# Sample-side retention work: PSUM bank of the turned head outputs, and the order of state updates and the current-token product on the Vector engine

A Trainium2 kernel in raw Bass, reviewed for correctness before it was run.

## The reference

~~~python
import math
import jax, jax.numpy as jnp
from jax import lax
import numpy as np
D_MODEL = 1024
BATCH = 1
SEQ = 256
DEPTH = 2
DEC_BATCH = 8
DEC_SEQ = 1
PAST_LEN = 2048
PAGE_SIZE = 128
N_RET_LAYERS = (DEPTH + 1) // 2
N_HG_LAYERS = DEPTH // 2
RET_HEADS = 4
RET_DK = D_MODEL // RET_HEADS
RET_DV = 2 * D_MODEL // RET_HEADS
RET_QK = RET_HEADS * RET_DK
RET_V = RET_HEADS * RET_DV
HG_EXPAND = 128
HG_HEADS = D_MODEL // HG_EXPAND
HG_DK = HG_EXPAND
HG_DV = D_MODEL // HG_HEADS
HG_W = HG_HEADS * HG_DK
D_FF = 2816
N_EXPERTS = 8
TOP_K = 2
D_FF_EXPERT = 3584
CHUNK = 64
ROPE_THETA = 10000.0
NORM_EPS = 1e-6
GN_EPS = 1e-5
kernel_name = "retnet_hgrn2_hybrid_moe_step"
F32 = jnp.float32
def rmsnorm(x, g, eps=NORM_EPS):
    xf = x.astype(F32)
    y = xf * lax.rsqrt(jnp.mean(xf * xf, axis=-1, keepdims=True) + eps)
    return (y * g.astype(F32)).astype(x.dtype)
def rotary(x, pos):
    half = x.shape[-1] // 2
    inv = jnp.power(ROPE_THETA, -jnp.arange(half, dtype=F32) / half)
    ang = pos[:, None] * inv[None, :]
    cos = jnp.cos(ang)[None, :, None, :]
    sin = jnp.sin(ang)[None, :, None, :]
    x1, x2 = x[..., :half], x[..., half:]
    return jnp.concatenate([x1 * cos - x2 * sin, x2 * cos + x1 * sin], axis=-1)
def to_chunks(a, c):
    b, l = a.shape[0], a.shape[1]
    return jnp.moveaxis(a.reshape(b, l // c, c, *a.shape[2:]), 1, 0)
def from_chunks(a):
    a = jnp.moveaxis(a, 0, 1)
    return a.reshape(a.shape[0], a.shape[1] * a.shape[2], *a.shape[3:])
def retention_scan(q, k, v, s0):
    l, h = q.shape[1], q.shape[2]
    c = math.gcd(l, CHUNK)
    log_gamma = jnp.log1p(-jnp.exp2(-5.0 - jnp.arange(h, dtype=F32)))
    t = jnp.arange(c, dtype=F32)
    rel = t[:, None] - t[None, :]
    causal = rel >= 0
    decay_mask = jnp.where(causal[None], jnp.exp(jnp.where(causal, rel, 0.0)[None] * log_gamma[:, None, None]), 0.0)
    decay_in = jnp.exp((t + 1.0)[:, None] * log_gamma[None, :])
    decay_out = jnp.exp((c - 1.0 - t)[:, None] * log_gamma[None, :])
    decay_chunk = jnp.exp(c * log_gamma)
    def step(s, xs):
        qc, kc, vc = xs
        scores = jnp.einsum('bthd,bshd->bhts', qc, kc) * decay_mask[None]
        o = jnp.einsum('bhts,bshe->bthe', scores, vc) + jnp.einsum('bthd,bhde->bthe', qc * decay_in[None, :, :, None], s)
        s_new = s * decay_chunk[None, :, None, None] + jnp.einsum('bshd,bshe->bhde', kc * decay_out[None, :, :, None], vc)
        return s_new, o
    s_fin, o = lax.scan(step, s0, (to_chunks(q, c), to_chunks(k, c), to_chunks(v, c)))
    return from_chunks(o), s_fin
def hgrn_scan(q, k, logf, i, s0):
    l = q.shape[1]
    c = math.gcd(l, CHUNK)
    tri = jnp.tril(jnp.ones((c, c), dtype=bool))
    def step(s, xs):
        qc, kc, gc, ic = xs
        b = jnp.cumsum(gc, axis=1)
        diff = b[:, :, None] - b[:, None, :]
        w = jnp.exp(jnp.where(tri[None, :, :, None, None], diff, -jnp.inf))
        a = jnp.einsum('bthd,btshd->bhts', qc, w * kc[:, None])
        o = jnp.einsum('bhts,bshe->bthe', a, ic) + jnp.einsum('bthd,bhde->bthe', qc * jnp.exp(b), s)
        b_last = b[:, -1]
        s_new = s * jnp.exp(b_last)[..., None] + jnp.einsum('bshd,bshe->bhde', kc * jnp.exp(b_last[:, None] - b), ic)
        return s_new, o
    xs = (to_chunks(q, c), to_chunks(k, c), to_chunks(logf, c), to_chunks(i, c))
    s_fin, o = lax.scan(step, s0, xs)
    return from_chunks(o), s_fin
def retention_mixer(h, w_in, gn_g, w_out, s0, pos):
    bsz, l, _ = h.shape
    proj = h @ w_in
    q, k, v, g = jnp.split(proj, [RET_QK, 2 * RET_QK, 2 * RET_QK + RET_V], axis=-1)
    q = rotary(q.reshape(bsz, l, RET_HEADS, RET_DK).astype(F32), pos)
    k = rotary(k.reshape(bsz, l, RET_HEADS, RET_DK).astype(F32), pos) * (RET_DK ** -0.5)
    v = v.reshape(bsz, l, RET_HEADS, RET_DV).astype(F32)
    o, s = retention_scan(q, k, v, s0.astype(F32))
    mu = jnp.mean(o, axis=-1, keepdims=True)
    var = jnp.mean(jnp.square(o - mu), axis=-1, keepdims=True)
    on = (o - mu) * lax.rsqrt(var + GN_EPS) * gn_g.astype(F32).reshape(RET_HEADS, RET_DV)
    o = (jax.nn.silu(g.astype(F32)) * on.reshape(bsz, l, RET_V)).astype(h.dtype)
    return o @ w_out, s
def hgrn_mixer(h, w_in, lb, norm_g, w_out, s0):
    bsz, l, _ = h.shape
    proj = h @ w_in
    q, f, i, g = jnp.split(proj, 4, axis=-1)
    q = jax.nn.silu(q.astype(F32)).reshape(bsz, l, HG_HEADS, HG_DK)
    forget = lb[None, None, :] + (1.0 - lb[None, None, :]) * jax.nn.sigmoid(f.astype(F32))
    k = (1.0 - forget).reshape(bsz, l, HG_HEADS, HG_DK)
    logf = jnp.log(forget).reshape(bsz, l, HG_HEADS, HG_DK)
    i = i.astype(F32).reshape(bsz, l, HG_HEADS, HG_DV)
    o, s = hgrn_scan(q, k, logf, i, s0.astype(F32))
    on = o * lax.rsqrt(jnp.mean(o * o, axis=-1, keepdims=True) + NORM_EPS) * norm_g.astype(F32).reshape(HG_HEADS, HG_DV)
    o = (jax.nn.silu(g.astype(F32)) * on.reshape(bsz, l, HG_HEADS * HG_DV)).astype(h.dtype)
    return o @ w_out, s
def swiglu(h, wg, wu, wd):
    return (jax.nn.silu(h @ wg) * (h @ wu)) @ wd
def moe_swiglu(h, router, wg, wu, wd):
    probs = jax.nn.softmax((h @ router).astype(F32), axis=-1)
    vals, idx = lax.top_k(probs, TOP_K)
    vals = vals / jnp.sum(vals, axis=-1, keepdims=True)
    combine = jnp.sum(jax.nn.one_hot(idx, N_EXPERTS, dtype=F32) * vals[..., None], axis=-2)
    out = jnp.zeros(h.shape, F32)
    for e in range(N_EXPERTS):
        out = out + combine[..., e:e + 1] * swiglu(h, wg[e], wu[e], wd[e]).astype(F32)
    return out.astype(h.dtype)
def trunk(x, ret_states, hg_states, pos, state_dtype,
          norm_mix_g, norm_ffn_g, final_norm_g, ret_w_in, ret_gn_g, ret_w_out,
          hg_w_in, hg_lb_param, hg_norm_g, hg_w_out, ffn_w_gate, ffn_w_up, ffn_w_down,
          moe_router, moe_w_gate, moe_w_up, moe_w_down):
    p = jax.nn.softmax(hg_lb_param.astype(F32), axis=0)
    lbs = jnp.cumsum(p, axis=0) - p[0:1]
    new_ret, new_hg = [], []
    for layer in range(DEPTH):
        j = layer // 2
        h = rmsnorm(x, norm_mix_g[layer])
        if layer % 2 == 0:
            out, s = retention_mixer(h, ret_w_in[j], ret_gn_g[j], ret_w_out[j], ret_states[j], pos)
            new_ret.append(s.astype(state_dtype))
        else:
            out, s = hgrn_mixer(h, hg_w_in[j], lbs[layer], hg_norm_g[j], hg_w_out[j], hg_states[j])
            new_hg.append(s.astype(state_dtype))
        x = x + out
        h = rmsnorm(x, norm_ffn_g[layer])
        if layer % 2 == 0:
            x = x + swiglu(h, ffn_w_gate[j], ffn_w_up[j], ffn_w_down[j])
        else:
            x = x + moe_swiglu(h, moe_router[j], moe_w_gate[j], moe_w_up[j], moe_w_down[j])
    return rmsnorm(x, final_norm_g), jnp.stack(new_ret), jnp.stack(new_hg)
def setup_inputs(seed: int = 0) -> dict:
    key = jax.random.key(seed)
    ks = jax.random.split(key, 24)
    nrm = lambda k, shape, s: jax.random.normal(k, shape, F32) * s
    d = D_MODEL
    return {
        "x_prompt": nrm(ks[0], (BATCH, SEQ, d), 1.0),
        "x_sample": nrm(ks[1], (DEC_BATCH, DEC_SEQ, d), 1.0),
        "state_retention": nrm(ks[2], (N_RET_LAYERS, DEC_BATCH, RET_HEADS, RET_DK, RET_DV), 0.1),
        "state_hgrn": nrm(ks[3], (N_HG_LAYERS, DEC_BATCH, HG_HEADS, HG_DK, HG_DV), 0.5),
        "norm_mix_g": 1.0 + nrm(ks[4], (DEPTH, d), 0.02),
        "norm_ffn_g": 1.0 + nrm(ks[5], (DEPTH, d), 0.02),
        "final_norm_g": 1.0 + nrm(ks[6], (d,), 0.02),
        "ret_w_in": nrm(ks[7], (N_RET_LAYERS, d, 2 * RET_QK + 2 * RET_V), d ** -0.5),
        "ret_gn_g": 1.0 + nrm(ks[8], (N_RET_LAYERS, RET_V), 0.02),
        "ret_w_out": nrm(ks[9], (N_RET_LAYERS, RET_V, d), RET_V ** -0.5),
        "hg_w_in": nrm(ks[10], (N_HG_LAYERS, d, 4 * HG_W), d ** -0.5),
        "hg_lb_param": 1.0 + nrm(ks[11], (DEPTH, HG_W), 0.1),
        "hg_norm_g": 1.0 + nrm(ks[12], (N_HG_LAYERS, HG_HEADS * HG_DV), 0.02),
        "hg_w_out": nrm(ks[13], (N_HG_LAYERS, HG_HEADS * HG_DV, d), (HG_HEADS * HG_DV) ** -0.5),
        "ffn_w_gate": nrm(ks[14], (N_RET_LAYERS, d, D_FF), d ** -0.5),
        "ffn_w_up": nrm(ks[15], (N_RET_LAYERS, d, D_FF), d ** -0.5),
        "ffn_w_down": nrm(ks[16], (N_RET_LAYERS, D_FF, d), D_FF ** -0.5),
        "moe_router": nrm(ks[17], (N_HG_LAYERS, d, N_EXPERTS), d ** -0.5),
        "moe_w_gate": nrm(ks[18], (N_HG_LAYERS, N_EXPERTS, d, D_FF_EXPERT), d ** -0.5),
        "moe_w_up": nrm(ks[19], (N_HG_LAYERS, N_EXPERTS, d, D_FF_EXPERT), d ** -0.5),
        "moe_w_down": nrm(ks[20], (N_HG_LAYERS, N_EXPERTS, D_FF_EXPERT, d), D_FF_EXPERT ** -0.5),
    }
def reference(x_prompt, x_sample, state_retention, state_hgrn, norm_mix_g, norm_ffn_g, final_norm_g,
              ret_w_in, ret_gn_g, ret_w_out, hg_w_in, hg_lb_param, hg_norm_g, hg_w_out,
              ffn_w_gate, ffn_w_up, ffn_w_down, moe_router, moe_w_gate, moe_w_up, moe_w_down):
    weights = (norm_mix_g, norm_ffn_g, final_norm_g, ret_w_in, ret_gn_g, ret_w_out,
               hg_w_in, hg_lb_param, hg_norm_g, hg_w_out, ffn_w_gate, ffn_w_up, ffn_w_down,
               moe_router, moe_w_gate, moe_w_up, moe_w_down)
    bp, lp = x_prompt.shape[0], x_prompt.shape[1]
    ls = x_sample.shape[1]
    ret0 = jnp.zeros((N_RET_LAYERS, bp, RET_HEADS, RET_DK, RET_DV), F32)
    hg0 = jnp.zeros((N_HG_LAYERS, bp, HG_HEADS, HG_DK, HG_DV), F32)
    pos_p = jnp.arange(lp, dtype=F32)
    y_prompt, ret_p, hg_p = trunk(x_prompt, ret0, hg0, pos_p, x_prompt.dtype, *weights)
    pos_s = PAST_LEN + jnp.arange(ls, dtype=F32)
    y_sample, ret_s, hg_s = trunk(x_sample, state_retention, state_hgrn, pos_s, state_retention.dtype, *weights)
    return (y_prompt, y_sample, ret_p, ret_s, hg_p, hg_s)
_drawn_inputs = setup_inputs
def setup_inputs(seed=0):
    import zlib
    import numpy as np
    out = dict(_drawn_inputs(seed))
    spreads = {}
    factors = {}
    for name, (base, spread) in spreads.items():
        noise = np.random.default_rng([zlib.crc32(name.encode()), seed]).standard_normal(out[name].shape)
        drawn = base * np.exp(spread * noise) if base else spread * noise
        out[name] = __import__('jax').numpy.asarray(drawn.astype(out[name].dtype))
    for name, factor in factors.items():
        out[name] = (out[name] * factor).astype(out[name].dtype)
    return out
~~~

## The kernel before

This version passed the check below.

Parts that the change does not touch are left out, as marked.

~~~python
from contextlib import ExitStack
import numpy as np
import concourse.bass as bass
from concourse import mybir
ALU = mybir.AluOpType
ACT = mybir.ActivationFunctionType
F32 = mybir.dt.float32
F32R = mybir.dt.float32r
I32 = mybir.dt.int32
U32 = mybir.dt.uint32
AX = mybir.AxisListType
P = 128
D = 1024
KD = D // P
NP_ = 256
NS = 8
NT = NP_ + NS
PAST = 2048
RH, RDK, RDV = 4, 256, 512
HH = 8
FF = 2816
FT = FF // P
NE, FE = 8, 3584
C = 96
ROUNDS = -(-NT // C)
YROWS = -(-(ROUNDS * NE + 2) * C // P) * P
NEPS, GEPS = 1e-6, 1e-5
PIECE = 4096
RING = 7
DRING = 3
N_SLOT = 3
HI_SLOT = 4
MOE_SLOT = (0, 3, 5, 6, 1, 2, 4, RING)
MRING = len(MOE_SLOT)
FPL = 4
UNITS = 6
ZERO_PARTS = 10
TG = C // 32
HALF = FE // 2
GW = HALF // 4
HB = HALF // P
EXPERT = tuple((kind, h, z) for h in range(2) for kind in ("g", "u") for z in range(4)) + \
    tuple(("d", h, z) for h in range(2) for z in range(4))
EP = len(EXPERT)
GROUP_PIECES = 4
CONST = {}
_at = 0
for _n, _w in (("ident", P), ("mean_d", P), ("eps", 2),
               ("cos", NT), ("sin", NT), ("dmask", RH * 256), ("dout", 2 * RH), ("osel", NS), ("room", 96), ("ones", P), ("col_gn", 64), ("col_hg", 64), ("hsel", NS), ("work", 4 * NT),
               ("ltri", P), ("slot", C), ("exp8", 8), ("valid", 3), ("row_room", NP_), ("lvl", 7 * P), ("place", 1)):
    CONST[_n] = (_at, _at + _w)
    _at += _w
NCONST = _at
FIRST = CONST["cos"][0]
def constants():
# ... lines 56 to 61 left out
    inv = np.power(f(10000.0), -np.arange(half, dtype=f) / f(half)).astype(f)
    pos = np.concatenate([np.arange(NP_), PAST + np.zeros(NS)]).astype(f)
    ang = (pos[None, :] * inv[:, None]).astype(f)
    put("cos", np.cos(ang))
# ... lines 66 to 75 left out
    for st in range(2):
        for h in range(RH):
            do[:, st, h] = np.exp((NP_ - 1 - st * P - np.arange(P)) * lg[h]) * scale
    put("dout", do.astype(f))
    sel = np.zeros((P, NS), f)
# ... lines 81 to 107 left out
GAMMA = [float(np.float32(1.0 - 2.0 ** (-5 - h))) for h in range(RH)]
GAIN = (0, 16, 8)
GAIN3 = 24
VEC = {"mix": 0, "ffn": 16, "gn": 32, "hgn": 48, "lb": 56}
NVEC = 72
QK_TILES = [[2 * h, 2 * h + 1, 8 + 2 * h, 9 + 2 * h] for h in range(RH)]
PAIRS = NS * RH // 2
PAIR_TILE = [8 + 12 * p // 5 for p in range(PAIRS)]
TURN_TILE = [PAIR_TILE[4 * h + 3] + 2 for h in range(RH)]
NORM_TILE = {}
# ... lines 118 to 120 left out
SCALED_TILE = {28: 0, 34: 1, 42: 2}
GATES = {10: (8, 9), 11: (10,), 12: (11,), 9: ()}
NORM_BANK = {("mup", 0): 4, ("mu", 2): 4, ("var", 2): 4, ("mup", 3): 4, ("vap", 3): 4, ("mu", 3): 6, ("var", 3): 6}
def norms_after(t, *kinds):
    return [(kind, h) for kind, h in NORM_TILE if NORM_TILE[(kind, h)] == t and kind in kinds]
def pairs_after(t):
    return [p for p in range(PAIRS) if PAIR_TILE[p] == t]
def turns_after(t):
    return [h for h in range(RH) if TURN_TILE[h] == t]
HG_STEP = tuple(range(10))
HG_CROSS, HG_STATE = 8, 9
HG_TILE = [("hi", i) for i in range(8)] + [("hg", i) for i in range(8)]
HUNITS = 3
def products_after(t):
    return [p for p in range(len(HG_STEP)) if HG_STEP[p] == t]
def fills():
    order = []
    add = order.append
    for j in range(4):
        add((("xt", j), 4 + j))
    add((("xt", 4), 0))
    add((("xt", 5), 1))
    add((("xt", 6), 3))
    add((("ms", 0), 7))
    n = 0
    def tile(kind, i):
        nonlocal n
        add(((kind, i), n % 4))
        n += 1
    m = 0
    def ret_tile(kind, i):
        nonlocal m
        add(((kind, i), m % 3))
        m += 1
    def retention_fills(t):
        h, j = min(t // 8, RH), t % 8 if t < 8 * RH else t - 8 * RH
        ret_tile(*(("qk", QK_TILES[h][j]) if h < RH and j < 4 else ("v", 4 * h + j - 4) if h < RH else ("g", j)))
        if h and j == 0:
            add((("vtr", 4 * h - 1), 4))
            add((("sc", h - 1), 5))
        if h and j == 1:
            add((("kdt", h - 1), 4))
        if h and j in (2, 3):
            add((("o", h - 1, j - 2), 7 - j))
        if h and j == 4:
            add((("st", h - 1, 0), 5))
            add((("st", h - 1, 1), 4))
        if h < RH and j > 4:
            add((("vtr", 4 * h + j - 5), 4))
        if h < RH and j == 7:
            add((("kq", h), 5))
        for p in pairs_after(t):
            if p % 4 == 0:
                add((("orow", p // 4), 3))
            for u in (2 * p, 2 * p + 1):
                add((("vb", u), 6 + u % 2))
        for g in turns_after(t):
            add((("sot", g), 5))
        for name in norms_after(t, "mup", "mu", "vap", "var"):
            add((name, NORM_BANK.get(name, 5)))
    for t in range(8 * RH + 16):
        retention_fills(t)
    for kind in ("mup", "mu", "vap", "var"):
        add(((kind, RH - 1), NORM_BANK[(kind, RH - 1)]))
    for i in range(8):
        tile("wo", i)
    add((("ms", 1), 7))
    for i in range(FT):
        tile("fg", i)
        tile("fu", i)
    for i in range(8):
        tile("fd", i)
    add((("ms", 2), 7))
    for i in range(8):
        tile("hf", i)
    for i in range(8):
        tile("hq", i)
    for t in range(16):
        add((HG_TILE[t], t % 2))
        if 1 <= t <= 9:
            add((("itr", t - 1), (t - 1) % 2))
        if t == 10:
            for j in range(2):
                add((("srow", j), 3 - j))
        if 1 <= t <= 8:
            add((("ib", 0, t - 1), 3))
            add((("ib", 1, t - 1), 2))
        for p in products_after(t):
            for j in range(2 if p == HG_CROSS else 4):
                add(((("kt", j) if p == HG_STATE else ("cr", j) if p == HG_CROSS else ("lv", p, j)), 4 + j))
        if t == 12:
            for j in range(4):
                add((("ho", j), 4 + j))
        if t == 13:
            for j in range(2):
                add((("hs", j), 2 + j))
            add((("hvar", 0), 4))
    for h in range(HH):
        add((("hrs", h), (5, 6, 7, 4, 2, 3)[h % 6]))
    assert n % 4 == 0
    for i in range(8):
        add((("hw", i), i % 3))
        if i == 0:
# ... lines 224 to 237 left out
def hybrid_step(nc, ins, outs):
    FILL, BANKS = fills()
    with ExitStack() as ctx:
        def sb(name, shape, dt=F32, scope=ctx):
            return scope.enter_context(nc.sbuf_tensor(name, shape, dt))
        def sem(name):
            return ctx.enter_context(nc.semaphore(name))
# ... lines 245 to 279 left out
        ps = ctx.enter_context(nc.psum_tensor("ps", [P, 8, 512], F32))
# ... lines 281 to 317 left out
        gT = part(arena, 4224, 16, NT)
        oT = part(arena, 8448, 16, NT)
        rot = part(arena, 12672, 4, NT)
        o_sq = cc("work").rearrange("p (e t) -> p e t", e=4)
# ... lines 322 to 330 left out
        ksmp = part(small, 0, 8, 8)
        v_smp = part(small, 160, 16, NS)
        kq_smp = part(small, 288, 2, NS)
        h_hi = part(h_parts, 0, KD, NT)
# ... lines 335 to 349 left out
        itmp = part(arena, 13568, 2, NT)
        q_dec = part(ring, scratch, 8, NP_)
        span = [hf[:, :, 0:NP_]]
        for l in range(1, 8):
            span.append(part(ring, scratch + 4096 - (4096 >> l), 8, NP_ >> l))
        hs_out = part(ring, scratch, 8, P)
        hunit = [part(ring, a, NS, P) for a in (scratch + 4096, scratch + 5120, spare)]
# ... lines 357 to 382 left out
        RB = frees_at
# ... lines 384 to 423 left out
        y_scr = nc.dram_tensor("y_scr", (YROWS, D), F32)
# ... lines 425 to 551 left out
        HG_ORDER = (1, 0, 2, 3)
# ... lines 553 to 558 left out
        NDENSE = len(dense)
        LAST_READ = {0: ("hg", 7), 1: ("hw", 3), 2: ("hw", 7), N_SLOT: ("hg", 7), HI_SLOT: ("hw", 7)}
# ... lines 561 to 593 left out
        NB = len(blocks)
        DEPTH = {"wo": 16, "fd": FT}
        LAST_BLOCK = {}
# ... lines 597 to 637 left out
        X_AT = 12
        POS_BANK = 6
# ... lines 640 to 726 left out
        def _(pool):
# ... lines 728 to 737 left out
            for u in range(UNITS):
                load_state(u)
            for p_ in range(PAIRS):
                for u in (2 * p_, 2 * p_ + 1):
                    b, h = unit_of(u)
                    freed(pool, ("vb", u))
                    pool.dma_start(ret_out[b, h], unit[:, u % UNITS, :].rearrange("p (k e) -> p k e", k=2))\
                        .then_inc(unit_out[u % UNITS], 16)
                for u in (2 * p_ + 4, 2 * p_ + 5):
                    if UNITS <= u < NS * RH:
                        load_state(u)
            for h in range(UNITS):
                pool.wait_ge(unit_out[h], 16 * len(range(h, NS * RH, UNITS)))
            pool.wait_ge(s_store, 16 * RH)
            filled(pool, ("sot", RH - 1))
            pool.wait_ge(scaled_ok, RH)
            nc.gpsimd.memset(hq_pad, 0.0).then_inc(hq_zero, 1)
# ... lines 755 to 764 left out
            for c in range(ZERO_PARTS):
                consumed(pool, LAST_BLOCK[("fgu", c)])
                w = YROWS // P // ZERO_PARTS
                pool.dma_start(by_tile[:, w * c:w * c + w, :], zeros.to_broadcast([P, w, D])).then_inc(zero_stored, 16)
            for h in range(HH):
                freed(pool, ("ib", 1, h))
# ... lines 771 to 799 left out
        def _(act):
            A = nc.scalar
# ... lines 802 to 822 left out
            def high_part(n):
# ... lines 824 to 829 left out
                A.copy(block_hi(n), block_raw(n)).then_inc(fw_hi_ok, 1)
            def ahead(name):
                for n in blocks_of(name):
                    if n + FPL < NB:
# ... lines 834 to 837 left out
            def norm_square(h):
                freed(act, ("mu", h))
                A.activation(o_sq, oT[:, 4 * h:4 * h + 4, :], ACT.Square).then_inc(sq_ok, 1)
            def norm_root(h):
                filled(act, ("var", h))
# ... lines 843 to 845 left out
            def head_high(h):
                A.copy(o_hi[:, 4 * h:4 * h + 4, :], oT[:, 4 * h:4 * h + 4, :]).then_inc(o_hi_ok, 1)
            act.wait_ge(pad_zero, 1)
            A.activation(table_mark[:, 0:1], ring[:, spare:spare + 1], ACT.Sqrt)
# ... lines 850 to 868 left out
            for t in range(8 * RH + 16):
# ... lines 870 to 872 left out
                if h < RH and j < 4:
                    ahead(("qk", QK_TILES[h][j]))
                elif h < RH:
                    i = 4 * h + j - 4
                    ahead(("v", i))
                else:
                    ahead(("g", j))
                    freed(act, ("g", j))
                    A.activation(gT[:, j, :], gT[:, j, :], ACT.Silu).then_inc(g_silu, 1)
# ... lines 882 to 891 left out
                if h and j in (2, 3):
                    z = j - 2
                    filled(act, ("o", g, z))
                    frees(A.copy(oT[:, 4 * g + 2 * z:4 * g + 2 * z + 2, 0:NP_],
                                 bank(("o", g, z)).rearrange("p (a t) -> p a t", a=2)), ("o", g, z))
                if h and j == 4:
# ... lines 898 to 903 left out
                for p_ in pairs_after(t):
                    hd = p_ // 4
                    if p_ % 4 == 3:
                        filled(act, ("orow", hd))
                        if hd:
                            filled(act, ("sot", hd - 1))
                        frees(A.copy(o_rows, bank(("orow", hd))), ("orow", hd))
                    else:
                        act.wait_ge(unit_pe, 3 * hd + p_ % 4 + 1)
                    for u in (2 * p_, 2 * p_ + 1):
                        S = unit[:, u % UNITS, :]
# ... lines 915 to 969 left out
            for h in range(HH):
                ahead(("hf", h))
                if h == 0:
                    root(2)
# ... lines 974 to 997 left out
            for h in range(HH):
                ahead(("hq", h))
                freed(act, ("hq", h))
                A.activation(hq[:, h, :], hq[:, h, :], ACT.Silu).then_inc(q_ok, 1)
            for t in range(16):
# ... lines 1003 to 1013 left out
                if t == 11:
                    for j in range(2):
                        filled(act, ("srow", j))
                        frees(A.copy(oH[:, 4 * j:4 * j + 4, NP_:NT].rearrange("p h (r c) -> p h c r", c=4),
                                     bank(("srow", j)).rearrange("p (h c r) -> p h c r", h=4, c=4)[:, :, :, 0:2]), ("srow", j))
                ahead((kind, i))
                if kind == "hg":
                    freed(act, (kind, i))
                    A.activation(hgt[:, i, :], hgt[:, i, :], ACT.Silu).then_inc(hgate_ok, 1)
                if t < HH:
                    act.wait_ge(hu_in[t % HUNITS], 16 * (t // HUNITS + 1))
                    for b in range(NS):
                        S = hunit[t % HUNITS][:, b, :]
                        d = A.activation(S, S, ACT.Copy, scale=fsmp[:, t, b:b + 1])
                    d.then_inc(hu_decayed, 1)
                if t == 12:
                    for j in range(4):
                        filled(act, ("ho", j))
                        frees(A.copy(oH[:, 2 * j:2 * j + 2, 0:NP_], bank(("ho", j)).rearrange("p (a t) -> p a t", a=2)),
                              ("ho", j))
                    for j in range(2):
# ... lines 1035 to 1064 left out
            for i in range(8):
                ahead(("hw", i))
            x_squares(0)
            act.wait_ge(x_pad_ok, 1)
# ... lines 1069 to 1124 left out
        def _(dve):
            V = nc.vector
# ... lines 1127 to 1137 left out
            filled(dve, ("xt", 4))
            frees(V.tensor_copy(xT[:, :, NP_:NT], bank(("xt", 4))[:, 0:64].rearrange("p (a t) -> p a t", a=8)),
                  ("xt", 4))
            filled(dve, ("xt", 5))
# ... lines 1142 to 1168 left out
            def low_part(n):
                dve.wait_ge(fw_hi_ok, n + 1)
                V.tensor_tensor(block_lo(n), block_raw(n), block_hi(n).bitcast(F32), ALU.subtract).then_inc(fw_lo_ok, 1)
            def ahead(name):
                for n in blocks_of(name):
                    if n + FPL < NB:
# ... lines 1175 to 1205 left out
            def update(u):
# ... lines 1207 to 1210 left out
                for k in range(2):
                    S = unit[:, j, 512 * k:512 * k + 512]
# ... lines 1213 to 1215 left out
            def pad_q(h):
                dve.wait_ge(qk_ready, rotated[0])
                if h == 0:
                    dve.wait_ge(pad_zero, 2)
                if h >= 2:
                    filled(dve, ("orow", h - 2))
                for k in range(2):
                    i = V.tensor_scalar(q_pad[:, h % 2, 8 * k:8 * k + 8, 0].rearrange("p (c r) -> p c r", c=2),
                                        qT[:, 2 * h + k, NP_:NT].rearrange("p (r c) -> p c r", c=2), GAMMA[h], None,
                                        ALU.mult)
                i.then_inc(q_pad_ok, 1)
            def o_head(h):
                return oT[:, 4 * h:4 * h + 4, :]
            def gate(j):
                dve.wait_ge(g_silu, j + 1)
                gain = vec[:, VEC["gn"] + j:VEC["gn"] + j + 1]
                if j < 4 * RH - 4:
                    i = V.scalar_tensor_tensor(out=oT[:, j, :], in0=oT[:, j, :], scalar=gain, in1=gT[:, j, :],
                                               op0=ALU.mult, op1=ALU.mult)
                else:
                    i = V.tensor_scalar(gT[:, j, :], gT[:, j, :], gain, None, ALU.mult)
                if j % 4 == 3:
                    i.then_inc(gated_ok, 1)
            def turned(h):
                filled(dve, ("sot", h))
                freed(dve, ("kq", h))
                o = oT[:, 4 * h:4 * h + 4, NP_:NT]
                frees(V.tensor_tensor(o, o, bank(("sot", h))[:, 0:32].rearrange("p (a b) -> p a b", a=4), ALU.add),
                      ("sot", h))
            def centred(h):
                filled(dve, ("mu", h))
                frees(V.tensor_tensor(o_head(h), o_head(h), bank(("mu", h))[:, 0:NT].unsqueeze(1).to_broadcast([P, 4, NT]),
                                      ALU.subtract), ("mu", h))
            def normalized(h):
                freed(dve, ("var", h))
                link(V.reciprocal(group_std, group_std))
                V.tensor_tensor(o_head(h), o_head(h), group_std.unsqueeze(1).to_broadcast([P, 4, NT]), ALU.mult)\
                    .then_inc(scaled_ok, 1)
            def head_low(h):
                dve.wait_ge(o_hi_ok, h + 1)
                V.tensor_tensor(o_lo[:, 4 * h:4 * h + 4, :], o_head(h), o_hi[:, 4 * h:4 * h + 4, :].bitcast(F32),
                                ALU.subtract).then_inc(o_ok, 1)
            rotated = [0]
            for t in range(8 * RH + 16):
                h, j = min(t // 8, RH), t % 8 if t < 8 * RH else t - 8 * RH
                g = h - 1
                if t == 1:
                    row_scale(0)
                    dve.wait_ge(s_rot, 16)
                    for tab in (cos, sin):
                        i = V.tensor_tensor(tab, tab, rstd[:, :], ALU.mult)
                    link(i)
                if h < RH and j in (1, 3):
                    rotate(h + 4 * (j // 2))
                    if j == 1:
                        pad_q(h)
                    else:
                        dve.wait_ge(qk_ready, 2 * (h + 1))
                        link(V.tensor_scalar(ksmp[:, 2 * h:2 * h + 2, :], kT[:, 2 * h:2 * h + 2, NP_:NT], RDK ** -0.5,
                                             None, ALU.mult))
                        if h:
                            filled(dve, ("kq", h - 1))
                        V.tensor_tensor(kq_smp, ksmp[:, 2 * h:2 * h + 2, :], qT[:, 2 * h:2 * h + 2, NP_:NT], ALU.mult)\
                            .then_inc(k_smp_ok, 1)
                    if t == 1:
                        low_part(3)
                        filled(dve, ("xt", 6))
                        frees(V.tensor_copy(vec[:, 16:NVEC], bank(("xt", 6))[:, 0:NVEC - 16]), ("xt", 6))
                    for m in range(2):
                        ahead(("qk", QK_TILES[h][j - 1 + m]))
                if h < RH and j >= 4:
                    i = 4 * h + j - 4
                    filled(dve, ("v", i))
                    if i >= 2:
                        filled(dve, ("vtr", i - 2))
                    V.tensor_tensor(tmpT[:, i % 2, 0:NP_], bank(("v", i))[:, 0:NP_], rstd[:, 0:NP_], ALU.mult)
                    frees(V.tensor_tensor(v_smp[:, i, :], bank(("v", i))[:, NP_:NT], rstd[:, NP_:NT], ALU.mult), ("v", i))
                    ahead(("v", i))
                    if j > 4:
                        v_rows(4 * h + j - 5)
                if h == RH:
                    if j == 5:
                        filled(dve, ("st", 3, 1))
                    scaled(gT[:, j, :], ("g", j))
                    for hd in turns_after(t):
                        turned(hd)
                    for p_ in pairs_after(t - 1):
                        update(2 * p_)
                        update(2 * p_ + 1)
                    ahead(("g", j))
                if t in SCALED_TILE and h == RH:
                    normalized(SCALED_TILE[t])
                if h == RH and j:
                    for g_ in GATES.get(j, (j - 1,)):
                        if g_ % 4 == 0 and g_ < 4 * RH - 4:
                            dve.wait_ge(scaled_ok, g_ // 4 + 1)
                        gate(g_)
                if h == RH and j in (6, 10):
                    head_low(j // 4 - 1)
                if h < RH and j == 7:
                    freed(dve, ("v", 4 * h + 3))
                    filled(dve, ("kq", h))
                    frees(V.tensor_tensor(oT[:, 4 * h:4 * h + 4, NP_:NT], v_smp[:, 4 * h:4 * h + 4, :],
                                          bank(("kq", h))[:, 0:NS].unsqueeze(1).to_broadcast([P, 4, NS]), ALU.mult),
                          ("kq", h))
                if h and j == 0:
                    v_rows(4 * h - 1)
                    dve.wait_ge(s_c2, 16)
                    filled(dve, ("sc", g))
                    if g:
                        filled(dve, ("o", g - 1, 1))
                    s = bank(("sc", g))
                    V.tensor_tensor(prob[:, 0:256], s[:, 0:256], dmask[:, g, :], ALU.mult)
                    frees(V.tensor_tensor(prob[:, 256:384], s[:, 256:384], dmask[:, g, 0:P], ALU.mult), ("sc", g))
                for p_ in pairs_after(t - 1) if h < RH else ():
                    update(2 * p_)
                    update(2 * p_ + 1)
                for hd in turns_after(t) if h < RH else ():
                    turned(hd)
                for _, hd in norms_after(t, "mu"):
                    centred(hd)
                if t in SCALED_TILE and h < RH:
                    normalized(SCALED_TILE[t])
            gate(4 * RH - 1)
            last = RH - 1
            centred(last)
            pending = []
            for n in range(W0, F0):
                i = blocks[n][0][1]
                if n == W0 + 1:
                    dve.wait_ge(gated_ok, RH)
                    dve.wait_ge(sq_ok, RH)
                    link(V.tensor_tensor(o_head(last), o_head(last), gT[:, 4 * last:4 * last + 4, :], ALU.mult))
                    head_low(last - 1)
                    normalized(last)
                if n == W0 + 3:
                    head_low(last)
                if block_closes(n):
                    filled(dve, ("wo", i))
                    frees(V.tensor_tensor(xT[:, i, :], xT[:, i, :], bank(("wo", i))[:, 0:NT], ALU.add), ("wo", i))
                if n == F0 - 1:
                    freed(dve, ("wo", 7))
                    for m in (6, 7):
                        gain_low(1, h_hi, h_lo, m)
                    pending = []
                low_part(n + FPL)
                if block_closes(n) and n < F0 - 1:
                    for m in pending:
                        freed(dve, ("wo", m))
                        gain_low(1, h_hi, h_lo, m)
                    pending = [i]
            for h in range(UNITS):
                dve.wait_ge(unit_out[h], 16 * len(range(h, NS * RH, UNITS)))
            dve.wait_ge(s_store, 16 * RH)
            for n in range(F0, F1):
                kind, i = blocks[n][0]
                if n == F0:
                    low_part(n + FPL)
                    row_scale(1)
                if kind == "fg":
                    scaled(sg[:, i % 2, :], ("fg", i))
                if kind == "fu":
# ... lines 1378 to 1400 left out
            def forget(h):
                dve.wait_ge(f_sig, h + 1)
                link(V.tensor_scalar(hf[:, h, :], hf[:, h, :], oml[:, h:h + 1], lb[:, h:h + 1], ALU.mult, ALU.add))
                V.tensor_scalar(hk[:, h, :], hf[:, h, :], -1.0, 1.0, ALU.mult, ALU.add)
                V.tensor_copy(fsmp[:, h, :], hf[:, h, NP_:NT]).then_inc(f_ok, 1)
            for h in range(HH):
                if h == 0:
                    ahead(("hf", h))
                    row_scale(2)
                scaled(hf[:, h, :], ("hf", h))
                if h:
                    ahead(("hf", h))
                    forget(h - 1)
            forget(HH - 1)
            def decayed_q(h):
                dve.wait_ge(q_ok, h + 1)
                i = V.tensor_tensor(q_dec[:, h, :], hq[:, h, 0:NP_], span[0][:, h, :], ALU.mult)
                if h == HH - 1:
                    i.then_inc(lev_x, 1)
# ... lines 1420 to 1425 left out
            def operands(p):
                l = p - 2
                m = 1 << l
                filled(dve, ("lv", p - 1, 3) if p <= HG_CROSS else ("cr", 1))
                n = NP_ // (2 * m)
                f = halves(span[l], 1)
                if p < HG_CROSS:
                    x = halves(q_dec, m)[:, :, :, m:]
                    V.tensor_tensor(x, x, f[:, :, :, 0:1].to_broadcast([P, 8, n, m]), ALU.mult)
                elif p == HG_CROSS:
                    x = q_dec[:, :, P + m:P + 2 * m]
                    V.tensor_tensor(x, x, f[:, :, 1, 0:1].to_broadcast([P, 8, m]), ALU.mult)
                x = halves(hk[:, :, 0:NP_], m)[:, :, :, 0:m]
                V.tensor_tensor(x, x, f[:, :, :, 1:2].to_broadcast([P, 8, n, m]), ALU.mult).then_inc(lev_x, 1)
            def choose(p):
                if p:
                    freed(dve, ("lv", p - 1, 3))
                for j in range(4):
# ... lines 1444 to 1446 left out
                    if p == 0:
                        i = V.tensor_tensor(dst, src, ident.unsqueeze(1).to_broadcast([P, 4, P]), ALU.mult)
                    else:
                        i = V.copy_predicated(dst, lvl[:, p - 1, :].unsqueeze(1).to_broadcast([P, 4, P]), src)
                    frees(i, ("lv", p, j))
            def update_head(h):
                S = hunit[h % HUNITS]
                dve.wait_ge(hu_decayed, h + 1)
                for z in range(2):
                    filled(dve, ("ib", z, h))
                    for b in range(4 * z, 4 * z + 4):
                        i = V.scalar_tensor_tensor(out=S[:, b, :], in0=bank(("ib", z, h))[:, P * (b % 4):P * (b % 4) + P],
                                                   scalar=hk[:, h, NP_ + b:NP_ + b + 1], in1=S[:, b, :],
                                                   op0=ALU.mult, op1=ALU.add)
                        if b == 3:
# ... lines 1462 to 1470 left out
            for h in range(HH):
                scaled(hq[:, h, :], ("hq", h))
                ahead(("hq", h))
                if h < 7:
                    widen(h + 1)
# ... lines 1476 to 1478 left out
            for t in range(16):
# ... lines 1480 to 1488 left out
                if t == 15:
                    for h in range(4):
                        head_scaled(h)
                ahead(HG_TILE[t])
                if 1 <= t <= 8:
                    if t >= 3:
                        filled(dve, ("itr", t - 2))
                    else:
                        dve.wait_ge(hq_zero, 1)
                    V.tensor_copy(hq_pad[:, (t - 1) % 2, :, 0], hq[:, t - 1, NP_:NT]).then_inc(hq_pad_ok, 1)
                    update_head(t - 1)
                if t == 13:
# ... lines 1501 to 1516 left out
            V.tensor_tensor(w_gain, w_rt,
                            vec[:, GAIN3:GAIN3 + 8].unsqueeze(2).to_broadcast([P, 8, 8]), ALU.mult).then_inc(rt_ok, 1)
            V.memset(m8, 0.0)
            V.memset(ixf, 0.0)
# ... lines 1521 to 1523 left out
            for i in range(8):
                filled(dve, ("hw", i))
                frees(V.tensor_tensor(xT[:, i, :], xT[:, i, :], bank(("hw", i))[:, 0:NT], ALU.add), ("hw", i))
                ahead(("hw", i))
                if i == 6:
                    dve.wait_ge(sq_tok_ok, 3)
# ... lines 1530 to 1544 left out
            link(V.tensor_copy(ixf[0:NS, 2, :], ix[0:NS, 2, :]))
            experts = cc("exp8").unsqueeze(1).to_broadcast([P, 3, 8])
            for w in range(2):
                i = V.tensor_tensor(oab[:, w], experts, ixf[:, :, w:w + 1].to_broadcast([P, 3, 8]), ALU.is_equal)
            link(i)
            V.tensor_tensor(mm_[:, 0:2, :], oab[:, 0, 0:2, :], oab[:, 1, 0:2, :], ALU.add)
# ... lines 1551 to 1562 left out
            i.then_inc(sel_ok, 1)
            V.tensor_tensor(r1, rk[:, 0:3, :].unsqueeze(1).to_broadcast([P, 2, 3, 8]), oab, ALU.mult)
            frees(V.reduce_max(rounds_f[:, 0:1], rk[:, 3, :], AX.X), ("rk", 0))
            freed(dve, ("rk", 0))
# ... lines 1567 to 1570 left out
            for signal in (mult_ok, turn_ok, last_sel_ok):
                dve.sem_inc(signal, 1)
            V.tensor_tensor(top2, m8[:, :, 0:2], m8[:, :, 0:1].to_broadcast([P, 3, 2]), ALU.subtract).then_inc(e_in, 1)
            V.tensor_scalar(vt, va, float(C), None, ALU.is_ge)
            link(V.tensor_tensor(rowf, rowf, va, ALU.add))
# ... lines 1576 to 1589 left out
            for q in range(2):
                t0, t1 = 2 * q, min(2 * q + 2, TG)
                filled(dve, ("first", q))
                frees(V.tensor_tensor(first_rows[:, t0:t1], bank(("first", q))[:, 0:256 * (t1 - t0)].rearrange("p (t n) -> p t n", n=256),
                                      g_group.to_broadcast([P, t1 - t0, 256]), ALU.mult), ("first", q))
                freed(dve, ("first", q))
                i = turn_rows(first_rows, t0, t1)
# ... lines 1597 to 1603 left out
            link(V.tensor_scalar(last_row[:, 1:2], last_row[:, 0:1], float(NE * C), None, ALU.mult))
            V.tensor_tensor(wab, top2.rearrange("p t w -> p w t"), wsum.unsqueeze(1).to_broadcast([P, 2, 3]), ALU.mult)
            V.tensor_scalar(in_last, row_g, last_row[:, 1:2], None, ALU.is_ge)
            link(V.tensor_scalar(at_last, row_g, last_row[:, 1:2], 1.0, ALU.subtract, ALU.add))
# ... lines 1608 to 1611 left out
            link(V.tensor_tensor(pos_slot, at_last[:, 0, :], at_last[:, 1, :], ALU.add))
            V.tensor_copy(pos_wide, pos_slot.unsqueeze(2).to_broadcast([P, 3, P])).then_inc(last_pos_ok, 1)
            dve.wait_ge(route_ok, 1)
            rounds = dve.value_load(nri[0:1, 0:1], min_val=1, max_val=ROUNDS)
# ... lines 1616 to 1672 left out
        def _(pe):
# ... lines 1674 to 1775 left out
            def to_tokens(kind, src, dst, samples=True):
# ... lines 1777 to 1781 left out
                if samples:
                    i = nc.tensor.transpose(o[0:NS, 256:384], kind[:, NP_:NT], ident)
                close(i, dst)
            def scores(h):
# ... lines 1786 to 1820 left out
            def sample_kq(h):
                pe.wait_ge(k_smp_ok, h + 1)
                pe.wait_ge(s_c2, 16)
                claim(("kq", h))
                for k in range(2):
                    i = mm(bank(("kq", h))[:, 0:NS], ones, kq_smp[:, k, :], k == 0, k == 1)
                close(i, ("kq", h))
            def sample_pair(p_):
                h, r = p_ // 4, p_ % 4
                if r == 0:
                    pe.wait_ge(q_pad_ok, h + 1)
                    claim(("orow", h))
                for c in range(2):
                    u = 2 * p_ + c
                    pe.wait_ge(unit_s[u % UNITS], 16 * (u // UNITS + 1))
                    for k in range(2):
# ... lines 1837 to 1845 left out
                for c in range(2):
                    u = 2 * p_ + c
                    claim(("vb", u))
                    for e in range(4):
                        col = v_smp[:, 4 * h + e, 2 * r + c:2 * r + c + 1].to_broadcast([P, P])
                        i = nc.tensor.transpose(bank(("vb", u))[:, P * e:P * e + P], col, ident)
                    close(i, ("vb", u))
            def sample_turn(h):
                freed(pe, ("orow", h))
                claim(("sot", h))
                for e in range(4):
                    o = bank(("sot", h))[:, NS * e:NS * e + NS]
                    i = mm(o, o_rows[:, P * e:P * e + P], cc("osel"))
                close(i, ("sot", h))
            def norm_product(kind, h):
                name = (kind, h)
                if kind == "mup":
                    pe.wait_ge(s_c2, 16)
                    freed(pe, ("sot", h))
                    freed(pe, ("o", h, 0))
                    freed(pe, ("o", h, 1))
                if kind == "vap":
                    pe.wait_ge(sq_ok, h + 1)
                if kind in ("mup", "vap"):
                    claim(name)
                    for e in range(4):
                        x = oT[:, 4 * h + e, :] if kind == "mup" else o_sq[:, e, :]
                        i = mm(ps[32 * e:32 * e + 32, FILL[name][0], 0:NT], col_gn[:, 0, :], x)
                else:
# ... lines 1875 to 1878 left out
            for t in range(8 * RH + 16):
# ... lines 1880 to 1902 left out
                if h < RH and j == 7:
                    sample_kq(h)
                for p_ in pairs_after(t):
                    sample_pair(p_)
                for hd in turns_after(t):
                    sample_turn(hd)
# ... lines 1909 to 1960 left out
            def spread_i(h):
                for z in range(2):
                    claim(("ib", z, h))
                    for a in range(4):
                        col = itmp[:, h % 2, NP_ + 4 * z + a:NP_ + 4 * z + a + 1].to_broadcast([P, P])
                        i = nc.tensor.transpose(bank(("ib", z, h))[:, P * a:P * a + P], col, ident)
                    close(i, ("ib", z, h))
# ... lines 1968 to 2054 left out
            for h in range(HH):
                claim(("hrs", h))
                close(mm(bank(("hrs", h))[:, 0:NT], hsel[:, h:h + 1].to_broadcast([P, P]), rstd8), ("hrs", h))
            def finished_logits(k):
                freed(pe, ("hw", k))
# ... lines 2060 to 2092 left out
            for s in range(2):
                mm(rk[:, s + 1:4, :], ones, mm_[:, s:s + 1, :].to_broadcast([P, 3 - s, 8]), s == 0, False)
            for s in range(3):
                m = P if s < 2 else NS
# ... lines 2097 to 2204 left out
INPUTS = ["x_prompt", "x_sample", "state_retention", "state_hgrn", "norm_mix_g", "norm_ffn_g", "final_norm_g",
          "ret_w_in", "ret_gn_g", "ret_w_out", "hg_w_in", "hg_lb_param", "hg_norm_g", "hg_w_out", "ffn_w_gate",
          "ffn_w_up", "ffn_w_down", "moe_router", "moe_w_gate", "moe_w_up", "moe_w_down"]
OUTPUTS = [("y_p", (1, NP_, D)), ("y_s", (NS, 1, D)), ("ret_p", (1, 1, RH, RDK, RDV)),
           ("ret_s", (1, NS, RH, RDK, RDV)), ("hg_p", (1, 1, HH, P, P)), ("hg_s", (1, NS, HH, P, P))]
def kernel(**inputs):
# ... lines 2211 to 2215 left out
    ins = {n: nc.dram_tensor("in_" + n, a.shape, mybir.dt.from_np(a.dtype), kind="ExternalInput").ap()
           for n, a in arrays.items()}
    outs = {n: nc.dram_tensor("out_" + n, s, F32, kind="ExternalOutput").ap() for n, s in OUTPUTS}
# ... lines 2219 to 2222 left out
~~~

## The change

The change takes the turned sample outputs (`sot`) out of the crowded PSUM bank 5 and puts them in bank 3, which in the retention phase holds only the sample row accumulators. On the Vector engine, the state updates of the previous tile's pairs go to the front of each trip, so state slots can be stored and reloaded sooner. The query-key product for the current token moves ahead of the low-part weight work at a head's last value tile, so bank 5 is released earlier.

~~~diff
--- before.py
+++ after.py
@@ -174,9 +174,9 @@
                 add((("orow", p // 4), 3))
             for u in (2 * p, 2 * p + 1):
                 add((("vb", u), 6 + u % 2))
         for g in turns_after(t):
-            add((("sot", g), 5))
+            add((("sot", g), 3))
         for name in norms_after(t, "mup", "mu", "vap", "var"):
             add((name, NORM_BANK.get(name, 5)))
     for t in range(8 * RH + 16):
         retention_fills(t)
@@ -1258,8 +1258,11 @@
             rotated = [0]
             for t in range(8 * RH + 16):
                 h, j = min(t // 8, RH), t % 8 if t < 8 * RH else t - 8 * RH
                 g = h - 1
+                for p_ in pairs_after(t - 1) if h < RH else ():
+                    update(2 * p_)
+                    update(2 * p_ + 1)
                 if t == 1:
                     row_scale(0)
                     dve.wait_ge(s_rot, 16)
                     for tab in (cos, sin):
@@ -1289,11 +1292,17 @@
                     if i >= 2:
                         filled(dve, ("vtr", i - 2))
                     V.tensor_tensor(tmpT[:, i % 2, 0:NP_], bank(("v", i))[:, 0:NP_], rstd[:, 0:NP_], ALU.mult)
                     frees(V.tensor_tensor(v_smp[:, i, :], bank(("v", i))[:, NP_:NT], rstd[:, NP_:NT], ALU.mult), ("v", i))
-                    ahead(("v", i))
                     if j > 4:
                         v_rows(4 * h + j - 5)
+                    if j == 7:
+                        freed(dve, ("v", 4 * h + 3))
+                        filled(dve, ("kq", h))
+                        frees(V.tensor_tensor(oT[:, 4 * h:4 * h + 4, NP_:NT], v_smp[:, 4 * h:4 * h + 4, :],
+                                              bank(("kq", h))[:, 0:NS].unsqueeze(1).to_broadcast([P, 4, NS]), ALU.mult),
+                              ("kq", h))
+                    ahead(("v", i))
                 if h == RH:
                     if j == 5:
                         filled(dve, ("st", 3, 1))
                     scaled(gT[:, j, :], ("g", j))
@@ -1311,14 +1320,8 @@
                             dve.wait_ge(scaled_ok, g_ // 4 + 1)
                         gate(g_)
                 if h == RH and j in (6, 10):
                     head_low(j // 4 - 1)
-                if h < RH and j == 7:
-                    freed(dve, ("v", 4 * h + 3))
-                    filled(dve, ("kq", h))
-                    frees(V.tensor_tensor(oT[:, 4 * h:4 * h + 4, NP_:NT], v_smp[:, 4 * h:4 * h + 4, :],
-                                          bank(("kq", h))[:, 0:NS].unsqueeze(1).to_broadcast([P, 4, NS]), ALU.mult),
-                          ("kq", h))
                 if h and j == 0:
                     v_rows(4 * h - 1)
                     dve.wait_ge(s_c2, 16)
                     filled(dve, ("sc", g))
@@ -1326,11 +1329,8 @@
                         filled(dve, ("o", g - 1, 1))
                     s = bank(("sc", g))
                     V.tensor_tensor(prob[:, 0:256], s[:, 0:256], dmask[:, g, :], ALU.mult)
                     frees(V.tensor_tensor(prob[:, 256:384], s[:, 256:384], dmask[:, g, 0:P], ALU.mult), ("sc", g))
-                for p_ in pairs_after(t - 1) if h < RH else ():
-                    update(2 * p_)
-                    update(2 * p_ + 1)
                 for hd in turns_after(t) if h < RH else ():
                     turned(hd)
                 for _, hd in norms_after(t, "mu"):
                     centred(hd)
~~~

## The check

The check is the build for the chip, then a run in the instruction-level simulator with its race detector on. The run must end, and the outputs must be finite and agree with the reference within bounds. The ways it can end:

A. it passes
B. a data race: two accesses to the same memory (SBUF, PSUM or DRAM) that nothing orders, a PSUM bank conflict among them
C. a semaphore race: a wait that different increments can meet, or an increment or clear that is not ordered with a wait and can change what the wait sees
D. deadlock or hang: instructions wait on each other for ever, whether the build finds the cycle, the simulator stops, or the run times out
E. NaN or inf turns up in an output or on the way
F. wrong values: finite, but they differ from the reference by more than the check allows
G. a read of memory that was never written or still holds another tile's data, or an access out of bounds
H. the build refuses the kernel: no space, an operand or instruction that the hardware rules do not allow, or a check of the builder such as low-precision accumulation
I. the chip stops the program with an error

## The review, before the run

**Bank 3: `orow` and `sot` (highest risk).** Bank 3 now holds both `add((("orow", p // 4), 3))` and `add((("sot", g), 3))`.

`PAIR_TILE[p] = 8 + 12*p//5` gives 8, 10, 12, 15, 17, 20, 22, 24, 27, 29, 32, 34, 36, 39, 41, 44. `TURN_TILE[h] = PAIR_TILE[4h+3] + 2` gives 17, 26, 36, 46.

`fills()` adds the pairs of a tile before its turns. The bank 3 order in this phase is therefore xt6, orow0 (8), **orow1 (17), sot0 (17)**, sot1 (26), orow2 (27), **orow3 (36), sot2 (36)**, sot3 (46). The intended alternation orow h, sot h, orow h+1 holds only around tile 26. At tiles 17 and 36 the next head's accumulator enters first.

PE program order agrees with that list: `for p_ in pairs_after(t): sample_pair(p_)`, then `for hd in turns_after(t): sample_turn(hd)`. At t = 17:

- `sample_pair(4)` has h = 1, r = 0. It claims orow1; orow0 closed at tile 15 and ACT copies it out. The pair writes its part, and orow1 stays open for pairs 5, 6 and 7 at tiles 20, 22 and 24.
- `sample_turn(0)` passes `freed(pe, ("orow", 0))`, then runs `claim(("sot", 0))`. The preceding occupant of bank 3 is orow1, so the claim needs orow1 released.
- orow1 is released only by ACT's `frees(A.copy(o_rows, bank(("orow", hd))), ("orow", hd))`. That sits in the `p_ % 4 == 3` branch, at pair 7, after `filled(act, ("orow", hd))`. PE can fill orow1 only at tile 24, past the claim where it stands.

PE waits for ACT, and ACT waits for PE. The ACT branch closes a second cycle: `if hd: filled(act, ("sot", hd - 1))` makes the copy of orow1 wait for sot0, because both heads share `o_rows`. As a bank release count, sot0 needs three earlier fills released and only xt6 and orow0 are. In the old version sot was in bank 5, so orow1 could stay open beside it.

The body of `claim` is not shown. If it did not wait, sot0 would land in a bank with an open accumulation group. The Trainium skill's PSUM page says a second group's first matmul clears the written-bits of the whole bank over its quadrants, so orow1 would lose partial sums. Neither reading gives a pass.

**Updates at the front of the trip.** `update` at t consumes vb from `sample_pair` at t−1 and the ACT decay at t−1. PE's work at t−1 needs DVE results from t−1 or earlier, including low parts made `FPL` = 4 blocks ahead. No dependence on DVE work later in trip t appears. The `h == RH` branch keeps its own updates, and the new loop carries `if h < RH`, so none runs twice. At t = 18 the vb fills of pair 4 precede the stuck turn in PE order, so this wait is met. Safe.

**The kq product.** `freed(dve, ("v", 4h+3))` waits on a release issued just above it. `filled(dve, ("kq", h))` needs `sample_kq(h)` at the same tile, fed by `k_smp_ok` from j = 3. Moving it before `ahead` cannot starve PE, because `ahead` prepares later blocks. The write to `oT[:, 4h:4h+4, NP_:NT]` still precedes `turned(h)`. Safe.

**Bank 5 without sot.** kq, sc, o, st and the norm fills keep their relative order. Safe.

**The tail of bank 3.** sot1 is drained by `turned(1)` before orow2 is claimed at 27. sot3 at 46 precedes the bank's next `wo` tile. Safe.

**Shapes, dtypes, numerics.** Every moved statement keeps its operands; sot still uses columns 0:32 of its bank. No new uninitialised read or rounding.

The least trusted place is `claim(("sot", 0))` at tile 17. The same pattern waits at tile 36 with orow3 and sot2.

Chances: A 4%, B 2%, C 2%, D 88%, E 0.5%, F 2%, G 0.5%, H 1%, I 0%.

Forecast: D.

## The result

The version deadlocked.

~~~text
DeadlockException: Deadlock detected!
simulate(): machine quiescent with 24 timeline(s) still parked — deadlock:
  core 0 I-1004: parked on SemWait { wait: SyncWait { sync_type: semaphore, id: 111, ant_name: Some("bank_full0"), wait_mode: sem_ge_imm, wait_value: Some(8), wait_reg: None }, receive_overhead_ns: 8 }
  core 0 I-1006: parked on DeviceAcquire { device: Engine { engine: Activation, component: WAIT_STAGE }, role: OTHER, parts: DeviceParts { mask: 65535, mode: 0 } }
  core 0 I-1008: parked on DeviceAcquire { device: Engine { engine: Activation, component: WAIT_STAGE }, role: OTHER, parts: DeviceParts { mask: 65535, mode: 0 } }
  core 0 I-1010: parked on DeviceAcquire { device: Engine { engine: Activation, component: WAIT_STAGE }, role: OTHER, parts: DeviceParts { mask: 65535, mode: 0 } }
  core 0 I-2712: parked on SemWait { wait: SyncWait { sync_type: semaphore, id: 114, ant_name: Some("bank_full3"), wait_mode: sem_ge_imm, wait_value: Some(4), wait_reg: None }, receive_overhead_ns: 11 }
  core 0 I-5295: parked on DeviceAcquire { device: Engine { engine: PE, component: WAIT_STAGE }, role: OTHER, parts: DeviceParts { mask: 65535, mode: 0 } }
  core 0 I-5295: parked on SemWait { wait: SyncWait { sync_type: semaphore, id: 122, ant_name: Some("bank_free3"), wait_mode: sem_ge_imm, wait_value: Some(3), wait_reg: None }, receive_overhead_ns: 29 }
  core 0 I-5296: parked on DeviceAcquire { device: Engine { engine: PE, component: WAIT_STAGE }, role: OTHER, parts: DeviceParts { mask: 65535, mode: 0 } }
  core 0 I-5297: parked on DeviceAcquire { device: Engine { engine: PE, component: WAIT_STAGE }, role: OTHER, parts: DeviceParts { mask: 65535, mode: 0 } }
  core 0 I-5298: parked on DeviceAcquire { device: Engine { engine: PE, component: WAIT_STAGE }, role: OTHER, parts: DeviceParts { mask: 65535, mode: 0 } }
  core 0 I-5300: parked on DeviceAcquire { device: Engine { engine: PE, component: WAIT_STAGE }, role: OTHER, parts: DeviceParts { mask: 65535, mode: 0 } }
  core 0 I-668: parked on SemWait { wait: SyncWait { sync_type: semaphore, id: 125, ant_name: Some("bank_free6"), wait_mode: sem_ge_imm, wait_value: Some(6), wait_reg: None }, receive_overhead_ns: 8 }
  core 0 I-73: parked on SemWait { wait: SyncWait { sync_type: semaphore, id: 112, ant_name: Some("bank_full1"), wait_mode: sem_ge_imm, wait_value: Some(8), wait_reg: None }, receive_overhead_ns: 0 }
  Core 0: PE waits for ACT, ACT waits for PE.
  The program has branches, so an instruction said to be still to come may never run.
[cut]
~~~

## The repair

A later version passed the same check. Against the failing version:

~~~diff
--- before.py
+++ after.py
@@ -169,19 +169,19 @@
             add((("vtr", 4 * h + j - 5), 4))
         if h < RH and j == 7:
             add((("kq", h), 5))
         for p in pairs_after(t):
             if p % 4 == 0:
                 add((("orow", p // 4), 3))
             for u in (2 * p, 2 * p + 1):
                 add((("vb", u), 6 + u % 2))
         for g in turns_after(t):
-            add((("sot", g), 3))
+            add((("sot", g), 5))
         for name in norms_after(t, "mup", "mu", "vap", "var"):
             add((name, NORM_BANK.get(name, 5)))
     for t in range(8 * RH + 16):
         retention_fills(t)
     for kind in ("mup", "mu", "vap", "var"):
         add(((kind, RH - 1), NORM_BANK[(kind, RH - 1)]))
     for i in range(8):
         tile("wo", i)
     add((("ms", 1), 7))
~~~

## Why

**The fault.** The line `add((("sot", g), 3))` puts the turned head outputs in the bank that `add((("orow", p // 4), 3))` already uses. The order of fills in that bank then contradicts the lifetime of `orow`.

With `PAIR_TILE[p] = 8 + 12*p//5`, pairs 3 to 7 fall on tiles 15, 17, 20, 22 and 24. `TURN_TILE[0]` is 15 + 2 = 17, so head 1's first pair and head 0's turn share tile 17. `retention_fills` lists pairs before turns. Counted from 0, bank 3 holds xt6 (0), orow0 (1), orow1 (2), sot0 (3). Claiming sot0 therefore needs three releases, which is the tool's `bank_free3` with `wait_value: Some(3)` at I-5295 on PE.

**Code order.**
- PE, trip 17: `sample_pair(4)` claims orow1 and leaves it open for pairs 5, 6 and 7. `sample_turn(0)` follows and claims sot0.
- ACT, trip 24: `frees(A.copy(o_rows, bank(("orow", hd))), ("orow", hd))` is the only release of orow1. It stands behind `filled(act, ("orow", hd))`.
- PE, trips 20, 22 and 24: the pairs that complete orow1 all come after the trip 17 claim.

PE thus waits for a release that ACT can give only after later PE work. The tool says the same: "PE waits for ACT, ACT waits for PE."

**The other parked lines.** Bank 0 holds xt4 and then tiles 0, 3, 6, 9, 12, 15 and 18. `bank_full0` at 8 is therefore tile 18, which PE never starts. I-1004 is taken to be ACT because I-1006 to I-1010 queue behind it at the Activation wait stage. ACT thus stopped well before the copy in trip 24.

I-2712 waits for `bank_full3` at 4, which is sot0. This fits DVE in `turned(0)` at trip 17. ACT's own wait for sot0 comes after its wait for orow1, which it has not reached.

I-668 waits for `bank_free6` at 6. Bank 6 holds xt2 and then vb 0, 2, 4, 6 and 8, so this is Pool waiting for vb 8. `update(8)` frees it at the front of DVE's trip 18, behind `turned(0)`. `bank_full1` at 8 is tile 19 by the same counting. These waits are consequences of the stop.

**The repair.** Its one line returns sot to bank 5, and that version passed. It cures the fault: sot0 no longer needs orow1's release, so PE goes on to pairs 5 to 7. At tile 17 the preceding occupant of bank 5 is sc1, filled at tile 16 and released by DVE in trip 16.

The two DVE moves, updates to the front of the trip and the kq product before `ahead`, remain in the passing version. They did not cause the deadlock.

**Not settled.** The same order recurs at tile 36, where orow3 enters before sot2; the run never got there. Turning each head one tile earlier would give an alternating order (16, 25, 35, 45) and might allow bank 3; not run. The body of `claim` is left out, but the `bank_free3` wait shows that it waits. The engines of I-1004, I-2712 and I-668 are inferred, as is the release in `update`, whose body is partly left out; the message is cut.

## On a chip

The chip would hang too: the wait on `bank_free3` is part of the program, and the release it needs comes only after PE work queued behind it. This rests on the code order and on the Trainium skill's page on debugging hangs, which names an unsatisfiable set of semaphore waits as a cause; nothing was run on a chip.

## The review in hindsight

The review named the fault, the place and the letter. The deciding step was to write out bank 3's occupants in the order of `fills()`, with tile numbers, and to see "**orow1 (17), sot0 (17)**" where alternation was wanted. It then found the sole release of orow1 at trip 24. Its count, "three earlier fills released and only xt6 and orow0 are", is the tool's `wait_value: Some(3)`.

Two details differ from the run. The review traced ACT's part of the cycle through the copy of orow1 and a second cycle through `filled(act, ("sot", hd - 1))`. By the counts ACT stopped earlier, at tile 18's fill of bank 0, so that second cycle was never reached.

It also wrote of the update at t = 18, "so this wait is met". The vb fills are indeed made, but DVE parks in `turned(0)` at trip 17 and never gets to that wait, which is why Pool is left waiting for vb 8. `turned(0)` stands in the shown DVE loop. Neither point changes the forecast.

## What to carry to other kernels

When a fill moves to another PSUM bank, list that bank's whole sequence of occupants with trip numbers, and mark for each the trip that opens it and the trip that releases it. If an occupant stays open over several trips, no other claim on its bank that waits for its release may stand between its opening and its last write in the same engine's order. A bank that looks quiet on average can still collide on the few trips where two schedules round to the same tile; compute those trips.
